# A change to a kernel

A Trainium2 kernel in Tile. Each change is traced through the code before it is run; then its result is given, and at the end why.

## The inputs

From the reference program:

~~~python
D_MODEL = 1024
BATCH = 1
SEQ = 512
DEPTH = 1
N_MIXERS = 2
EXPAND = 2
BRANCH = EXPAND * D_MODEL
EPS = 1e-6
DA_HEAD = 64
DA_HEADS = BRANCH // (2 * DA_HEAD)
DA_VDIM = 2 * DA_HEAD
Q_BLOCK = 128
S5_GROUP = 16
S5_GROUPS = BRANCH // S5_GROUP
S5_STATE = 64
S5_CHUNK = 128
DT_MIN = 1e-3
DT_MAX = 1e-1
POOL_WINDOWS = (2, 4, 8, 16)
POOL_GROUPS = len(POOL_WINDOWS)
POOL_GROUP_DIM = D_MODEL // 8
POOL_WIDTH = POOL_GROUPS * POOL_GROUP_DIM
DN_HEAD_DIM = 128
DN_HEADS = D_MODEL // 128
DN_WIDTH = DN_HEADS * DN_HEAD_DIM
CONV_WIDTH = 4
CHUNK = 64
FFN_HIDDEN = ((8 * D_MODEL // 3) + 127) // 128 * 128
N_SUBLAYERS = 3
RMS_EPS = 1e-6
L2_EPS = 1e-6
MIX_IN_SIZES = (POOL_WIDTH, DN_WIDTH, DN_WIDTH, DN_WIDTH, DN_WIDTH, DN_HEADS, DN_HEADS, D_MODEL, D_MODEL)
MIX_IN_WIDTH = int(sum(MIX_IN_SIZES))
MIX_IN_SPLITS = tuple(int(s) for s in np.cumsum(MIX_IN_SIZES)[:-1])
_drawn_inputs = setup_inputs
def setup_inputs(seed=0):
    out = dict(first_inputs(seed))
    for name, value in second_inputs(seed + 1).items():
        if name != "x":
            out[name + "_2"] = value
    return out
def setup_inputs(seed=0):
    import zlib
    import numpy as np
    out = dict(_drawn_inputs(seed))
    spreads = {}
    factors = {'l0_norm_g': 3.021,
     'l0_q_norm_g': 5.514,
     'l0_k_norm_g': 7.018,
     'l0_lam_q1': 200.0,
     'l0_lam_k2': 3.317,
     'l0_head_norm_g': 5.757,
     'ada_b_2': 7.054,
     'norm_g_2': 3.883,
     'a_log_2': 3.242,
     'dn_norm_g_2': 23.126,
     'pool_scale_2': 12.499}
    for name, (base, spread) in spreads.items():
        noise = np.random.default_rng([zlib.crc32(name.encode()), seed]).standard_normal(out[name].shape)
        drawn = base * np.exp(spread * noise) if base else spread * noise
        out[name] = __import__('jax').numpy.asarray(drawn.astype(out[name].dtype))
    for name, factor in factors.items():
        out[name] = (out[name] * factor).astype(out[name].dtype)
    return out
~~~

## The kernel

This version passes the check below. Parts that the changes do not touch are left out, as marked.

~~~python
import math
import heapq
from contextlib import ExitStack
import concourse.bass as bass
import concourse.tile as tile
from concourse import mybir
from concourse._compat import with_exitstack
F32 = mybir.dt.float32
F32R = mybir.dt.float32r
AF = mybir.ActivationFunctionType
ALU = mybir.AluOpType
AX = mybir.AxisListType
P = 128
S = 512
NT = S // P
D = 1024
KD = D // P
EPS = 1e-6
NEG = -3.0e38
DA_HEADS = 16
BRANCH = 2048
LAM0 = 0.8 - 0.6
SLOPES = [2.0 ** (-8.0 * (i + 1) / DA_HEADS) for i in range(DA_HEADS)]
FFN = 2816
KF = FFN // P
SLOTS = 61
PRIO = 300
DL = dict(ada=25.0, qk=10.0, p0=10.0, wt=6.0, o=14.0, U=10.0, hn=8.0, lev=3.5, ch=2.2, cs=20.0, po=8.0, pr=18.0, T=3.0, hi=0, pairs=1)
ORDER = ("M1", "M4", "M6", "M7", "M5", "M2", "M3")
AHEAD = {"M6": ("M2",)}
TOTAL = [80, 80, 80, 60]
EXTRA = [4, 0, 0, 0, 0, 0, 0, 0]
class Net:
    def __init__(self, ctx, tc, a):
        self.tc, self.nc, self.a = tc, tc.nc, a
        nc = self.nc
        pool = lambda name, bufs=1, **k: ctx.enter_context(tc.tile_pool(name=name, bufs=bufs, **k))
        self.const = pool("const")
        self.hp = pool("hp")
        self.wp = pool("wp", 4)
        self.wk = pool("wk", SLOTS)
        self.sp = pool("sp", 4)
        self.dram = pool("dram", 1, space=bass.MemoryType.DRAM)
        self.ps = pool("ps", 1, space=bass.MemoryType.PSUM)
        self.now, self.seq, self.tasks = 0.0, 0, []
        self.mod, self.ada_queue, self.ada_busy, self.scratch, self.early = {}, [], False, None, []
        self.ident = self.const.tile([P, P], F32, name="ident")
        self.mhalf = self.const.tile([P, 8], F32, name="mhalf")
        nc.vector.memset(self.mhalf, -0.5)
        self.x = [None] * NT
    def later(self, delay, fn):
        heapq.heappush(self.tasks, (self.now + delay, self.seq, fn))
        self.seq += 1
    def spend(self, us):
        self.now += us
        while self.tasks and self.tasks[0][0] <= self.now:
            self.run(heapq.heappop(self.tasks)[2])
    def run_until(self, cond):
        while not cond():
            due, _, fn = heapq.heappop(self.tasks)
            self.now = max(self.now, due)
            self.run(fn)
    def run(self, fn):
        if DL["hi"]:
            with self.tc.high_priority(offset=DL["hi"]):
                fn()
        else:
            fn()
    def mm(self, out, a, b, start=True, stop=True, onto=False):
        self.nc.tensor.matmul(out, a, b, start=start, stop=stop, skip_group_check=onto)
        n = math.prod(b.shape[1:])
        self.now += 0.00167 * n if b.dtype == F32 else max(0.107, 0.00042 * n)
    def mm3(self, out, a, b, first, last, onto=False):
        self.mm(out, a[0], b[0], first, False, onto)
        self.mm(out, a[0], b[1], False, False, onto)
        self.mm(out, a[1], b[0], False, last, onto)
    def transpose4(self, out, src):
        for j in range(4):
            self.nc.tensor.transpose(out[:, j * P:(j + 1) * P], src(j), self.ident)
            self.now += 0.11
    def bank(self, name):
        return self.ps.tile([P, 512], F32, tag="b", name=name, bufs=8)
    def tile(self, name, dt=F32):
        return self.wk.tile([P, 512], dt, tag="w", name=name)
    def split(self, hi, lo, src):
        return (self.nc.scalar.copy(hi, src),
                self.nc.vector.tensor_tensor(lo, src, hi.bitcast(F32), op=ALU.subtract))
    def raw_w(self, src, kk, nn):
        raw = self.wp.tile([P, kk, nn], F32, tag="raw", name="raw", bufs=3)
        self.nc.sync.dma_start(raw, src.rearrange("(k p) n -> p k n", p=P))
        return raw
    def load_w(self, src, kk, nn):
        if self.early:
            return self.early.pop(0)
        return self.split_w(self.raw_w(src, kk, nn))
    def split_w(self, raw, pin=False):
        _, kk, nn = raw.shape
        hi = self.wp.tile([P, kk, nn], F32R, tag="whi", name="whi")
        lo = self.wp.tile([P, kk, nn], F32R, tag="wlo", name="wlo")
        ins = self.split(hi, lo, raw)
        if pin:
            for i in ins:
                self.tc.keep_in_program_order(i)
        return hi, lo
    def bcast(self, dst, row, eng=None):
        (eng or self.nc.gpsimd).dma_start(dst, row.unsqueeze(0).broadcast_to([P, row.shape[0]]))
    def load_x(self, t):
        self.x[t] = [self.tile("x") for _ in range(2)]
        for i in range(2):
            self.nc.sync.dma_start(self.x[t][i], self.a["x"][0, t * P:(t + 1) * P, i * 512:i * 512 + 512])
    def gemm_tok(self, act, kt, w, evict, tail=0, before=None):
        banks = {}
        ng = kt // 2
        def part(g, wt, t):
            if t not in banks:
                banks[t] = self.bank("acc")
            for j in range(2):
                k = 2 * g + j
                self.mm3(banks[t], act(k, t), (wt[0][:, j, :], wt[1][:, j, :]), k == 0, k == kt - 1)
                self.spend(0)
            if g == ng - 1:
                evict(t, banks[t])
        load = lambda g: self.load_w(w[g * 256:(g + 1) * 256, :], 2, 512)
        if ng <= 4 and not tail and DL["pairs"]:
            wts = [load(g) for g in range(ng)]
            for t0 in (0, 2):
                for g in range(ng):
                    for t in (t0, t0 + 1):
                        part(g, wts[g], t)
            return
        for g in range(ng - tail):
            wt = load(g)
            for t in range(NT):
                part(g, wt, t)
        if tail:
            wts = [load(g) for g in range(ng - tail, ng)]
            for t in range(NT):
                if before:
                    before(t)
                for i, wt in enumerate(wts):
                    part(ng - tail + i, wt, t)
    def gemm_feat(self, w, evict):
        banks = [self.bank("acc") for _ in range(2)]
        for g in range(2):
            hi, lo = self.load_w(w[g * 512:(g + 1) * 512, :], 4, 256)
            for n in range(2):
                for j in range(4):
                    k = 4 * g + j
                    c = slice(n * P, (n + 1) * P)
                    self.mm3(banks[n], (hi[:, j, c], lo[:, j, c]), self.hmov(k), k == 0, k == KD - 1)
                    self.spend(0)
                if g == 1:
                    evict(n, banks[n])
    def gemm_col(self, w, kt, mov, evict):
        hi, lo = self.load_w(w, kt, P)
        b = self.bank("acc")
        for k in range(kt):
            self.mm3(b, (hi[:, k, :], lo[:, k, :]), mov(k), k == 0, k == kt - 1)
            self.spend(0)
        evict(b)
    def gemm_quad(self, sta, evicts):
        banks = [self.bank("acc") for _ in range(4)]
        for half in range(2):
            self.run_until(lambda: self.ready >= 2 * half + 2)
            c = slice(256 * half, 256 * half + 256)
            for n in range(4):
                for k in range(KD):
                    self.mm3(banks[n][:, c], sta[n](k), tuple(h[:, k, c] for h in self.hT), k == 0, k == KD - 1)
                    self.spend(0)
                if half:
                    evicts[n](banks[n])
    MOVING = dict(M1="B11", M2="B21", M3="B22", M4="T4", M5="T1", M6="T2", M7="T3")
    PLACE = dict(M1=(0, 0), M2=(0, 0), M6=(1, 0), M7=(1, 1), M4=(2, 0), M5=(2, 1), M3=(2, 1))
    def quarter(self, src):
        if self.half is None:
            self.half = [self.wp.tile([P, 8, P], F32R, tag=n, name=n) for n in ("whi", "wlo")]
            hi, lo = (x[:, 0:4] for x in self.half)
        else:
            hi, lo = (x[:, 4:8] for x in self.half)
            self.half = None
        self.split(hi, lo, src)
        return hi, lo
    def fast_load(self, w):
        nc = self.nc
        raw = [self.wp.tile([P, 4, 256], F32, tag="raw", name="raw", bufs=3) for _ in range(2)]
        for g in range(2):
            nc.sync.dma_start(raw[g], w[g * 512:(g + 1) * 512, :].rearrange("(k p) n -> p k n", p=P))
        a11, a21, a12, a22 = (raw[i][:, :, c:c + P] for i in range(2) for c in (0, P))
        S1, S2, S3, S4 = (self.tile(f"S{i + 1}").rearrange("p (k n) -> p k n", k=4) for i in range(4))
        sub = lambda o, x, y, op=ALU.subtract, e=nc.vector: e.tensor_tensor(o, x, y, op=op)
        sub(S3, a11, a21, e=nc.gpsimd)
        sub(S1, a21, a22, ALU.add, nc.gpsimd)
        sub(S2, S1, a11)
        sub(S4, a12, S2, e=nc.gpsimd)
        return dict(M1=a11, M2=a12, M3=S4, M4=a22, M5=S1, M6=S2, M7=S3)
    def fast_feat(self, jobs):
        nc = self.nc
        self.half = None
        st = []
        two = lambda x: x.rearrange("p (b n) -> p b n", b=2)
        twice = lambda x: x.unsqueeze(1).broadcast_to([P, 2, 256])
        def load(i):
            st.append(dict(w=self.fast_load(jobs[i][0]), banks={}, st={}))
        def mul(i, m):
            d, need = st[i], self.MOVING[m]
            b, half = self.PLACE[m]
            if b not in d["banks"]:
                d["banks"][b] = self.bank("acc")
            out = d["banks"][b][:, 256 * half:256 * half + 256]
            self.run_until(lambda: self.parts.get(need, 0) >= 2)
            for x in AHEAD.get(m, ()) + (m,):
                if x not in d["st"]:
                    d["st"][x] = self.quarter(d["w"][x])
            hi, lo = d["st"][m]
            onto = m in ("M2", "M3")
            for k in range(4):
                self.mm3(out, (hi[:, k, :], lo[:, k, :]), self.quads[need](k), k == 0 and not onto, k == 3, onto)
                self.spend(0)
        def ends(i, m):
            d, bk = st[i], st[i]["banks"]
            add = lambda o, x, y: nc.vector.tensor_tensor(o, x, y, op=ALU.add)
            if m == "M1":
                d["u"], d["d0"], d["d1"] = self.tile("u"), self.tile("d0"), self.tile("d1")
                nc.scalar.copy(d["u"][:, :256], bk[0][:, :256])
            elif m == "M6":
                add(d["u"][:, 256:], d["u"][:, :256], bk[1][:, :256])
            elif m == "M7":
                add(d["u"][:, :256], d["u"][:, 256:], bk[1][:, 256:])
            elif m == "M5":
                add(two(d["d1"]), twice(d["u"][:, :256]), two(bk[2]))
            elif m == "M3":
                add(d["d0"][:, 256:], d["u"][:, 256:], bk[2][:, 256:])
                jobs[i][1](bk[0][:, :256], d["d0"], d["d1"])
        for q in self.late:
            self.later(0.2, lambda q=q: q[3](*q[:3]))
        for i in range(len(jobs)):
            load(i)
            for m in ORDER:
                mul(i, m)
                ends(i, m)
    def hact(self, k, t):
        return tuple(h[:, k, t * P:(t + 1) * P] for h in self.hT)
    def hmov(self, k):
        return self.hT[0][:, k, :], self.hT[1][:, k, :]
    def rstd(self, ssq, n, count):
        nc = self.nc
        ms = self.sp.tile([P, 8], F32, tag="ms", name="ms")
        nc.vector.tensor_scalar(ms[:, :n], ssq, 1.0 / count, EPS, op0=ALU.mult, op1=ALU.add)
        r = self.sp.tile([P, 8], F32, tag="rs", name="rs")
        nc.gpsimd.tensor_tensor(r[:, :n], ms[:, :n], self.mhalf[:, :n], op=ALU.pow)
        return r[:, :n]
    def norm_start(self, gain, shift, quads=False):
        self.scratch = None
        self.hT = [self.hp.tile([P, KD, S], F32R, tag=f"hT{i}", name=f"hT{i}") for i in range(2)]
        self.gain, self.shift, self.ready = gain, shift, 0
        if not quads:
            return self.norm_tile
        self.parts, self.rows_, self.quads, self.extra, self.late = {}, {}, {}, {}, []
        self.inside = dict(B11=(0, 0), B21=(4, 0), B12=(0, 256), B22=(4, 256), T1=(0, 256))
        for q, (k0, c) in self.inside.items():
            self.quads[q] = lambda k, k0=k0, c=c: tuple(h[:, k0 + k, c:c + 256] for h in self.hT)
        for q in ("T3", "T2", "T4"):
            x = [[self.tile(q, F32R).rearrange("p (k n) -> p k n", k=2) for _ in range(2)] for _ in range(2)]
            self.extra[q] = x
            self.quads[q] = lambda k, x=x: tuple(h[k // 2][:, k % 2, :] for h in x)
        return self.quad_tile
    def norm_reset(self):
        self.ssq = [self.sp.tile([P, 2], F32, tag="ssq", name="ssq") for _ in range(NT)]
    def norm_half(self, t, half):
        self.nc.scalar.activation(self.tile("tmp"), self.x[t][half], AF.Square,
                                  accum_out=self.ssq[t][:, half:half + 1])
    def norm_rstd(self, t):
        s = self.ssq[t]
        self.nc.vector.tensor_tensor(s[:, 0:1], s[:, 0:1], s[:, 1:2], op=ALU.add)
        return self.rstd(s[:, 0:1], 1, D)
    def norm_rows(self, t, r, half):
        nc = self.nc
        h = self.tile("hn")
        nc.vector.scalar_tensor_tensor(h, self.x[t][half], r, self.gain[half], op0=ALU.mult, op1=ALU.mult)
        if self.shift is not None:
            (nc.gpsimd if half else nc.vector).tensor_tensor(h, h, self.shift[half], op=ALU.add)
        return h
    def norm_tile(self, t, delay=None):
        delay = DL["hn"] if delay is None else delay
        r = self.norm_rstd(t)
        for half in range(2):
            h = self.norm_rows(t, r, half)
            def go(half=half, h=h):
                b = self.bank("sc")
                self.transpose4(b, lambda j: h[:, j * P:(j + 1) * P])
                ks = slice(4 * half, 4 * half + 4)
                ts_ = slice(t * P, (t + 1) * P)
                with self.tc.high_priority(offset=PRIO):
                    self.split(self.hT[0][:, ks, ts_], self.hT[1][:, ks, ts_], b.rearrange("p (k n) -> p k n", k=4))
                self.ready += half
            self.later(delay + 1.3 * half, go)
    def quad_tile(self, t):
        nc = self.nc
        r = self.norm_rstd(t)
        h0, h1 = (self.norm_rows(t, r, half) for half in range(2))
        def go(q, h, t):
            b = self.bank("sc")
            self.transpose4(b, lambda j: h[:, j * P:(j + 1) * P])
            c = slice(t % 2 * P, t % 2 * P + P)
            b4 = b.rearrange("p (k n) -> p k n", k=4)
            with self.tc.high_priority(offset=PRIO):
                if q in ("T2", "T3", "T4"):
                    hi, lo = self.extra[q]
                    for i in range(2):
                        self.split(hi[i][:, :, c], lo[i][:, :, c], b4[:, 2 * i:2 * i + 2])
                else:
                    k0, c0 = self.inside[q]
                    cs = slice(c0 + c.start, c0 + c.stop)
                    self.split(self.hT[0][:, k0:k0 + 4, cs], self.hT[1][:, k0:k0 + 4, cs], b4)
            self.parts[q] = self.parts.get(q, 0) + 1
            self.ready += q in ("B21", "B22")
        if t < 2:
            self.rows_[t] = h0, h1
            parts = (("B11", h0), ("B21", h1))
        else:
            p0, p1 = self.rows_[t - 2]
            T = {q: self.tile(q) for q in ("T1", "T2", "T3", "T4")}
            sub = lambda o, x, y, e=nc.vector: e.tensor_tensor(T[o], x, y, op=ALU.subtract)
            sub("T3", h1, h0, nc.gpsimd)
            sub("T1", h0, p0)
            sub("T2", h1, T["T1"])
            sub("T4", p1, T["T2"])
            parts = [("B12", h0), ("B22", h1)] + [(q, T[q]) for q in ("T3", "T2", "T4")]
            self.late.append(("T1", T["T1"], t, go))
        for i, (q, h) in enumerate(parts):
            self.later(DL["hn"] + 1.3 * i + (DL["T"] if q[0] == "T" else 0), lambda q=q, h=h: go(q, h, t))
    def gated_add(self, gate, squares, then=None):
        nc = self.nc
        def evict(half, t, bank):
            if half and then:
                with self.tc.high_priority(offset=PRIO):
                    finish(half, t, bank)
                    then(t)
            else:
                finish(half, t, bank)
        def finish(half, t, bank):
            if gate is None:
                nc.vector.tensor_tensor(self.x[t][half], bank, self.x[t][half], op=ALU.add)
            else:
                tmp = self.tile("tmp")
                nc.vector.tensor_tensor(tmp, bank, gate[half], op=ALU.mult)
                nc.vector.tensor_tensor(self.x[t][half], self.x[t][half], tmp, op=ALU.add)
            if squares:
                self.norm_half(t, half)
        return evict
    def ada_init(self):
        nc = self.nc
        self.silu_c = self.const.tile([P, KD], F32, name="silu_c")
        e = self.sp.tile([P, KD], F32, tag="ms", name="ec")
        nc.scalar.activation(e, self.cols[:, 3:11], AF.Exp, scale=-1.0)
        nc.vector.tensor_scalar(e, e, 1.0, None, op0=ALU.add)
        nc.vector.reciprocal(e, e)
        nc.vector.tensor_tensor(self.silu_c, self.cols[:, 3:11], e, op=ALU.mult)
        self.ones = self.const.tile([P, P], F32R, name="ones")
        nc.vector.tensor_scalar(self.ones, self.ident, 0.0, 1.0, op0=ALU.mult, op1=ALU.add)
    def ada(self, s, kind, step, scratch=False):
        nc, a = self.nc, self.a
        dst = self.mod[s, kind] = [None, None]
        if scratch:
            if self.scratch is None:
                self.scratch = [self.hp.tile([P, KD, S], dt, tag=f"hT{i}", name=f"ada{i}") for i, dt in ((0, F32), (1, F32R))]
                self.turn = {}
            sc = self.scratch
        def tile_(name, dt=F32, places=None):
            if not scratch:
                return self.tile(name, dt)
            n = self.turn[name] = self.turn.get(name, -1) + 1
            return sc[0 if dt == F32 else 1][:, places[n % len(places)], :]
        def one(k, half, acc):
            c0 = s * 3 * D + kind * D + half * 512
# ... lines 376 to 385 left out
            ab = self.tile("ab")
            self.bcast(ab, a["ada_b_2"][0, c0:c0 + 512])
            gb = None
            if kind == 1:
                gb = tile_("gb", places=(4, 5))
                self.bcast(gb, a["norm_g_2"][0, s, half * 512:half * 512 + 512])
            hi, lo = tile_("ahi", F32R, (0, 1)), tile_("alo", F32R, (2, 3))
            self.split(hi, lo, acc)
            self.later(DL["ada"], lambda: go(half, hi, lo, ab, gb))
            if half == 0:
                self.later(step, lambda: one(0, 1, None))
            else:
                self.ada_busy = False
                self.later(step, self.ada_next)
        def go(half, hi, lo, ab, gb):
            b = self.bank("sc")
            self.mm(b, self.ones, hi, True, False)
            self.mm(b, self.ones, lo, False, True)
            nc.vector.tensor_tensor(ab, b, ab, op=ALU.add)
            if kind == 1:
                nc.vector.scalar_tensor_tensor(ab, ab, 1.0, gb, op0=ALU.add, op1=ALU.mult)
            if kind == 2 and s != 1:
                nc.vector.tensor_scalar(ab, ab, 0.5, None, op0=ALU.mult)
            dst[half] = ab
        self.ada_queue.append(lambda: one(0, 0, None))
        self.ada_next()
    def ada_next(self):
        if self.ada_queue and not self.ada_busy:
            self.ada_busy = True
            self.ada_queue.pop(0)()
    def ada_wait(self, *need):
        self.run_until(lambda: all(self.mod[n][1] is not None for n in need))
    def attention_layer(self):
        nc, a, sp = self.nc, self.a, self.sp
        small = lambda name, n=1: self.const.tile([P, n], F32, name=name)
# ... lines 421 to 423 left out
        for t in range(NT):
            self.load_x(t)
            if t < 3:
                raws.append(self.raw_w(w[t * 256:t * 256 + 256, 0:512], 2, 512))
            if t == 0:
                nc.sync.dma_start(self.ident, a["k_ident"])
                gain = [self.tile("gain") for _ in range(2)]
# ... lines 431 to 435 left out
            self.norm_tile(t, 2.6 * t)
            if t < len(raws):
                early.append(self.split_w(raws[t], True))
        self.early = early
        d3 = self.tile("d3")
# ... lines 441 to 456 left out
        q_, k_, v_, z_, o_, og_, av_ = {}, {}, {}, {}, {}, {}, {}
        done = dict(attn=-1, og=0)
        def qk(g, which, tail=0):
            dst = [[self.tile("qkT", F32R) for _ in range(4)] for _ in range(2)]
            los = [self.tile("qkl", F32R) for _ in range(4)]
# ... lines 462 to 464 left out
            def across(out, src):
                nc.sync.dma_start(out.bitcast(F32), src.bitcast(F32))
            def evict(t, bank):
                raw = self.tile("qraw")
                nc.scalar.copy(raw, bank)
                sq = self.tile("sq")
                nc.scalar.activation(sq, raw, AF.Square)
                ss = sp.tile([P, 8], F32, tag="ss8", name="ss8")
                nc.vector.tensor_reduce(ss, sq.rearrange("p (h d) -> p h d", d=64), axis=AX.X, op=ALU.add)
                r = self.rstd(ss, 8, 64)
                r3 = raw.rearrange("p (h d) -> p h d", d=64)
                nc.gpsimd.tensor_tensor(r3, r3, r.unsqueeze(2).broadcast_to([P, 8, 64]), op=ALU.mult)
                self.later(DL["qk"] + 1.5 * t, lambda: trans(t, raw))
            def trans(t, raw):
                b = self.bank("tr")
# ... lines 480 to 502 left out
        def vg(g):
            v_[g] = [self.tile("v") for _ in range(NT)]
            self.gemm_tok(self.hact, KD, w[:, 2 * BRANCH + g * 512:2 * BRANCH + g * 512 + 512],
                          lambda t, bank: nc.scalar.copy(v_[g][t], bank))
        def zg(g):
            z = [self.tile("z") for _ in range(4)]
            for i in range(2):
                c0 = 3 * BRANCH + g * 512 + i * 256
                self.gemm_feat(w[:, c0:c0 + 256], lambda n, bank: nc.scalar.copy(z[2 * i + n], bank))
            for t in z:
                nc.scalar.activation(t, t, AF.Silu)
            z_[g] = z
            for i in range(4):
                if 4 * g + i in o_:
                    self.later(2.0 + 1.5 * i, lambda h=4 * g + i: og(h))
        def attn(g, total):
            step = [total / 4 * f for f in (0.13, 0.20, 0.29, 0.38)]
            def head(h):
                bias = self.tile("bias")
                nc.scalar.mul(bias, d3, SLOPES[h])
                st = sp.tile([P, 2, NT], F32, tag="st", name="st")
                rs = sp.tile([P, 2, NT], F32, tag="rsum", name="rsum")
                unit(h, 0, bias, st, rs)
            def unit(h, b, bias, st, rs):
                L = P * (b + 1)
                (qs, _), (ks, kl) = q_[g], k_[g]
                hs = slice(h % 4 * P, h % 4 * P + P)
                W = max(L, 256)
                mx = sp.tile([P, 2], F32, tag="mx", name="mx")
                p_ = []
                for m in range(2):
# ... lines 534 to 537 left out
                    pt = self.tile(f"p{m}")
                    nc.vector.tensor_tensor_reduce(pt[:, :L], s[:, :L], bias[:, S - L:], scale=1.0, scalar=NEG,
                                                   op0=ALU.add, op1=ALU.max, accum_out=mx[:, m:m + 1])
                    p_.append(pt)
                nc.vector.tensor_scalar(mx, mx, -1.0, None, op0=ALU.mult)
                for m in range(2):
                    nc.scalar.activation(p_[m][:, :L], p_[m][:, :L], AF.Exp, bias=mx[:, m:m + 1],
                                         accum_out=st[:, m, b:b + 1])
                nc.vector.reciprocal(rs[:, :, b], st[:, :, b])
                co = sp.tile([P, 1], F32, tag="co", name="co")
                nc.vector.scalar_tensor_tensor(co, st[:, 0, b:b + 1], nlam, rs[:, 1, b:b + 1], op0=ALU.mult, op1=ALU.mult)
                nc.vector.scalar_tensor_tensor(p_[0][:, :L], p_[1][:, :L], co, p_[0][:, :L], op0=ALU.mult, op1=ALU.add)
                self.later(DL["p0"] + b, lambda: trans(h, b, p_[0], rs))
                if b < NT - 1:
                    self.later(step[b], lambda: unit(h, b + 1, bias, st, rs))
                elif h % 4 < 3:
                    self.later(step[b], lambda: head(h + 1))
            def trans(h, b, p0, rs):
                tr = self.bank("tr")
                for c in range(b + 1):
                    nc.tensor.transpose(tr[:, c * P:(c + 1) * P], p0[:, c * P:(c + 1) * P], self.ident)
                    self.now += 0.11
                wt = self.tile("wt")
                nc.scalar.copy(wt[:, :P * (b + 1)], tr[:, :P * (b + 1)])
                self.later(DL["wt"], lambda: weigh(h, b, wt, rs))
            def weigh(h, b, wt, rs):
                if b == 0:
                    av_[h] = self.bank("av")
                av = av_[h]
                for c in range(b + 1):
                    self.mm(av[:, b * P:(b + 1) * P], wt[:, c * P:(c + 1) * P], v_[g][c][:, h % 4 * P:(h % 4 + 1) * P], c == 0, c == b)
                if b < NT - 1:
                    return
                o = self.tile("o")
# ... lines 572 to 574 left out
                sq = self.tile("sq")
                nc.scalar.activation(sq, o, AF.Square)
                ss = sp.tile([P, NT], F32, tag="ss4", name="ss4")
# ... lines 578 to 581 left out
                if g in z_:
                    self.later(DL["o"], lambda: og(h))
                if h % 4 == 3:
                    done["attn"] = g
            head(4 * g)
        def og(h):
            tr = self.bank("tr")
            self.transpose4(tr, lambda b: o_[h][:, b * P:(b + 1) * P])
            f = self.tile("ogf")
            nc.vector.scalar_tensor_tensor(f, tr, hg, z_[h // 4][h % 4], op0=ALU.mult, op1=ALU.mult)
            og_[h] = (self.tile("oghi", F32R), self.tile("oglo", F32R))
            self.split(*og_[h], f)
            done["og"] += 1
        def wo(g, ng=1, then=None):
            act = lambda k, t: tuple(o[:, t * P:(t + 1) * P] for o in og_[4 * g + k])
            need = lambda t: self.run_until(lambda: done["og"] >= 4 * (g + ng))
            if ng == 1:
                need(0)
            for half in range(2):
                ev = self.gated_add(None, then, self.lazily(then) if half and then else None)
                cs = slice(half * 512, half * 512 + 512)
                self.gemm_tok(act, 4 * ng, a["l0_w_out"][g * 512:(g + ng) * 512, cs], lambda t, b: ev(half, t, b),
                              2 * ng if half and then else 2 * (ng - 1), need)
        def attn_done(g):
            self.run_until(lambda: done["attn"] >= g)
        qk(0, 0, 4)
        qk(0, 1)
        self.ada_init()
        vg(0)
        attn(0, TOTAL[0])
        zg(0)
        self.ada(0, 0, 6)
        qk(1, 0)
        qk(1, 1)
        vg(1)
        attn_done(0)
        attn(1, TOTAL[1])
        zg(1)
        self.ada(0, 1, 6)
        qk(2, 0)
        qk(2, 1)
        vg(2)
        attn_done(1)
# ... lines 625 to 627 left out
        wo(0)
        qk(3, 0)
        qk(3, 1)
        vg(3)
        attn_done(2)
        attn(3, TOTAL[3])
        self.ada(0, 2, 3)
        wo(1)
        zg(2)
# ... lines 637 to 639 left out
    def ffn(self, s, win, wout, nxt):
        nc = self.nc
        sg, gT, gs = {}, {}, {}
        def gate(i):
            def done(bank, d0, d1):
                for o, d in ((d0[:, :256], bank), (d1, d1), (d0[:, 256:], d0[:, 256:])):
                    nc.scalar.activation(o, d, AF.Silu)
                sg[i] = d0, d1
            return done
        def up(i):
            def done(bank, *d):
                c = slice(0, 256), slice(256, 512)
                nc.vector.tensor_tensor(d[0][:, c[0]], bank, sg[i][0][:, c[0]], op=ALU.mult)
                nc.gpsimd.tensor_tensor(d[1], d[1], sg[i][1], op=ALU.mult)
                nc.gpsimd.tensor_tensor(d[0][:, c[1]], d[0][:, c[1]], sg[i][0][:, c[1]], op=ALU.mult)
                for n in range(2):
                    gT[2 * i + n] = d[n]
            return done
        if s == 2:
            self.ada(2, 2, 3.0)
        wts = [self.load_w(win[g * 512:(g + 1) * 512, c0:c0 + 256], 4, 256) for c0 in (0, FFN) for g in range(2)]
        sta = lambda n: lambda k: tuple(x[:, k % 4, n % 2 * P:n % 2 * P + P] for x in wts[n // 2 * 2 + k // 4])
        first = [self.tile("d0") for _ in range(2)]
        sg[0] = first
        def ev_up(n, bank):
            gT[n] = sg[0][n]
            nc.vector.tensor_tensor(gT[n], bank, gT[n], op=ALU.mult)
# ... lines 667 to 671 left out
        def act(k, t):
            if k not in gs:
                gs[k] = self.tile("gs", F32R), self.tile("gs", F32R)
                self.split(*gs[k], gT[k])
            return tuple(g[:, t * P:(t + 1) * P] for g in gs[k])
        if s == 0:
            self.ada(1, 0, 2.5, True)
            self.ada(1, 1, 2.5, True)
        self.ada_wait((s, 2))
        self.norm_reset()
# ... lines 682 to 684 left out
    def lazily(self, make):
        fn = []
        def call(t):
            if not fn:
                fn.append(make())
            fn[0](t)
        return call
    def next_norm(self, s):
        self.ada_wait((s, 0), (s, 1))
        return self.norm_start(self.mod[s, 1], self.mod[s, 0], s != 1)
    def mixer(self):
        nc, a, sp = self.nc, self.a, self.sp
        H = 8
        win = a["mix_w_in_2"][0]
        C = self.const
        sl = lambda t: slice(t * P, (t + 1) * P)
        ch = lambda x: x.rearrange("p (t n) -> p t n", t=NT)
        bc4 = lambda x: x.unsqueeze(2).broadcast_to([P, NT, P])
        small = lambda name, n=NT: sp.tile([P, n], F32, tag=f"sm{n}", name=name, bufs=24 if n == NT else 4)
        cst = self.tile("cst")
# ... lines 705 to 711 left out
        Q_ = [self.tile(f"Q{i}") for i in range(3)]
        for q in Q_:
            nc.gpsimd.memset(q, 0.0)
        G = lambda name: C.tile([P, H, NT], F32, name=name)
        beta, gc, egc = G("beta"), G("gc"), G("egc")
        gdram = self.dram.tile([H, S], F32, name="gdram")
        fl = lambda x: x.rearrange("p h t -> p (h t)")
        st = {"gates": False, "qkv": -1, "delta": -1, "og": 0}
        def ev_ba(bank):
            ba = self.tile("ba")
            nc.scalar.copy(ba[:16], bank[:16, :])
            self.later(1.5, lambda: ba_trans(ba))
        def ba_trans(ba):
# ... lines 725 to 729 left out
            work = self.tile("gwork")
# ... lines 731 to 753 left out
            def cumsum():
                cs = self.bank("sc")
                self.mm(cs[:, :32], tri, fl(y))
                nc.vector.tensor_copy(fl(gc), cs[:, :32])
                nc.scalar.activation(egc, gc, AF.Exp)
                self.later(1.0, rows)
            def rows():
                tr2 = self.bank("sc")
                nc.tensor.transpose(tr2[:32, :P], fl(gc), self.ident)
                gt = self.tile("gt")
                nc.vector.tensor_copy(gt[:32, :P], tr2[:32, :P])
                nc.gpsimd.dma_start(gdram.rearrange("h (t n) -> (h t) n", n=P), gt[:32, :P])
                st["gates"] = True
            self.later(DL["cs"], cumsum)
        conv_out = {}
        def ev_conv(n):
            def ev(bank):
                r = self.tile("cvr")
                nc.scalar.copy(r, bank)
                y = self.tile("cvy")
                nc.scalar.activation(y, bank, AF.Copy, scale=cw[:, 3, n:n + 1])
                for j in (1, 2, 3):
                    nc.vector.scalar_tensor_tensor(y[:, j:], r[:, :S - j], cw[:, 3 - j, n:n + 1], y[:, j:],
                                                   op0=ALU.mult, op1=ALU.add)
                nc.scalar.activation(y, y, AF.Silu)
                conv_out[n] = y
            return ev
        def conv(n):
            self.gemm_col(win[:, 512 + n * P:512 + (n + 1) * P], KD, self.hmov, ev_conv(n))
        def mm4(out, a_, b_, t0=0, cols=lambda x: x):
            for t in range(t0, NT):
                self.mm(cols(out[:, sl(t)]), a_[:, sl(t)], cols(b_[:, sl(t)]))
        def delta(h):
            yq, yk, yv = conv_out[h], conv_out[8 + h], conv_out[16 + h]
            d = {}
            def decays():
                row = self.tile("row")
                self.bcast(row, gdram[h], nc.gpsimd)
                E, ET, er = self.tile("E"), self.tile("ET"), self.tile("er")
                nc.vector.tensor_tensor(ch(E), ch(row), bc4(gc[:, h, :]), op=ALU.subtract)
                ekd = small("ekd")
                nc.vector.tensor_tensor(ekd, ch(row)[:, :, P - 1], gc[:, h, :], op=ALU.subtract)
                nc.gpsimd.affine_select(ch(ET), ch(E), [[0, NT], [1, P]], ALU.is_ge, NEG, base=0, channel_multiplier=-1)
                nc.gpsimd.affine_select(ch(E), ch(E), [[0, NT], [-1, P]], ALU.is_gt, -NEG, base=0, channel_multiplier=1)
                egl = small("egl")
                d.update(E=E, ET=ET, qd=er, egl=egl, ekd=ekd)
                self.later(4.0, lambda: exps(row, E, ET, er, egl, ekd))
            def exps(row, E, ET, er, egl, ekd):
                nc.scalar.activation(er, row, AF.Exp)
                nc.scalar.activation(egl, ch(row)[:, :, P - 1], AF.Exp)
                nc.scalar.activation(ekd, ekd, AF.Exp)
                nc.scalar.activation(ET, ET, AF.Exp)
                nc.scalar.activation(E, E, AF.Exp, scale=-1.0)
                nc.vector.tensor_tensor(er, yq, er, op=ALU.mult)
            def products():
# ... lines 809 to 811 left out
                kt = self.tile("kt")
                nc.scalar.copy(kt, trk)
                sq = self.tile("sq")
                nc.scalar.activation(sq, trk, AF.Square)
                nc.vector.tensor_reduce(ssq[:, NT:], ch(sq), axis=AX.X, op=ALU.add)
                trq = self.bank("sc")
                self.transpose4(trq, lambda t: yq[:, sl(t)])
                sq = self.tile("sq")
                nc.scalar.activation(sq, trq, AF.Square)
                nc.vector.tensor_reduce(ssq[:, 0:NT], ch(sq), axis=AX.X, op=ALU.add)
                nc.vector.tensor_scalar(ssq, ssq, EPS, None, op0=ALU.add)
                r = small("rqk", 2 * NT)
# ... lines 824 to 833 left out
            def products2():
# ... lines 835 to 839 left out
                substitution()
                qk = self.bank("sc")
                mm4(qk, yk, yq)
                nc.vector.tensor_tensor(ET, qk, ET, op=ALU.mult)
                kd = self.tile("kd")
                nc.vector.tensor_tensor(ch(kd), ch(kt), bc4(d["ekd"]), op=ALU.mult)
                nc.vector.tensor_tensor(ch(kt), ch(kt), bc4(d["bB"]), op=ALU.mult)
                d["kd"] = kd
                self.later(2.0, values)
            def values():
                trv = self.bank("sc")
                self.transpose4(trv, lambda t: yv[:, sl(t)])
                vb = self.tile("vb")
                for t in range(NT):
                    nc.scalar.activation(vb[:, sl(t)], trv[:, sl(t)], AF.Copy, scale=d["bv"][:, t:t + 1])
                d["vb"] = vb
            def substitution():
                A = d["E"]
                tmp = self.tile("abd")
                nc.vector.tensor_tensor(ch(tmp), ch(A), bmask.unsqueeze(1).broadcast_to([P, NT, P]), op=ALU.mult)
                Ac = sp.tile([P, NT, 16], F32, tag="Ac", name="Ac", bufs=1)
                nc.vector.tensor_reduce(Ac, tmp.rearrange("p (t b j) -> p t j b", t=NT, b=8), axis=AX.X, op=ALU.add)
                La = [self.tile("La").rearrange("p (i t j) -> p i t j", i=8, t=NT) for _ in range(2)]
                xs = sp.tile([P, NT, 16], F32, tag="xs", name="xs", bufs=1)
                pr = sp.tile([P, NT, 16], F32, tag="pr", name="pr", bufs=1)
                nc.vector.tensor_copy(xs, delta0.unsqueeze(1).broadcast_to([P, NT, 16]))
                def shuffles(i0):
                    for i in range(max(i0, 1), i0 + 4):
                        nc.vector.stream_shuffle(La[i // 8][:, i % 8], Ac, [i] * 16 + [16 + i] * 16)
                    self.later(0.7, (lambda: shuffles(i0 + 4)) if i0 < 12 else (lambda: solve(0)))
                def solve(j0):
                    for j in range(j0, min(j0 + 3, 15)):
                        for i0, i1, L in ((j + 1, 8, La[0]), (max(j + 1, 8), 16, La[1])):
                            if i0 < i1:
                                o8 = i0 // 8 * 8
                                nc.vector.tensor_tensor(pr[:, :, i0:i1], L[:, i0 - o8:i1 - o8, :, j].rearrange("p i t -> p t i"),
                                                        xs[:, :, j:j + 1].broadcast_to([P, NT, i1 - i0]), op=ALU.mult)
                        nc.vector.tensor_tensor(xs[:, :, j + 1:], xs[:, :, j + 1:], pr[:, :, j + 1:], op=ALU.subtract)
                    self.later(0.7, (lambda: solve(j0 + 3)) if j0 < 12 else expand)
                def expand():
                    U = self.tile("U")
                    b8 = lambda x, n: x.unsqueeze(n).broadcast_to([P, NT, 8, 16])
                    nc.vector.tensor_tensor(U.rearrange("p (t b i) -> p t b i", t=NT, b=8), b8(xs, 2),
                                            b8(bmask.rearrange("p (b i) -> p b i", b=8), 1), op=ALU.mult)
                    d["U"] = U
                    self.later(DL["U"], lambda: inverse(0))
                self.later(2.0, lambda: shuffles(0))
            def inverse(lev):
                s = 16 << lev
                odd = lambda x: x.rearrange("p (u two s) -> p u two s", two=2, s=s)[:, :, 1, :]
                A, U, Q = d["E"], d["U"], Q_[lev]
                qp = self.bank("sc")
                mm4(qp, A, U, cols=odd)
                na = 4 // (1 << lev)
                msk = mq[lev].rearrange("p (a s) -> p a s", s=s).unsqueeze(1).broadcast_to([P, NT, na, s])
                v4 = lambda x: x.rearrange("p (t a two s) -> p t a two s", t=NT, two=2, s=s)[:, :, :, 1, :]
                nc.vector.tensor_tensor(v4(Q), v4(qp), msk, op=ALU.mult)
                xp = self.bank("sc")
                self.transpose4(xp, lambda t: U[:, sl(t)])
                X = self.tile("X")
                nc.scalar.copy(X, xp)
                def second():
                    up = self.bank("sc")
                    mm4(up, X, Q, cols=odd)
                    nc.vector.tensor_tensor(odd(U), odd(U), odd(up), op=ALU.subtract)
                    self.later(DL["lev"], (lambda: inverse(lev + 1)) if lev < 2 else weights)
                self.later(DL["lev"], second)
            def weights():
                wp_ = self.bank("sc")
                mm4(wp_, d["kt"], d["U"], 1)
                wT = self.tile("wT")
                nc.scalar.mul(wT[:, P:], wp_[:, P:], -1.0)
                d["wT"] = wT
                d["ob"] = self.bank("acc")
                self.later(DL["lev"], lambda: chunk(0, None))
            def chunk(t, S_):
                vp = self.bank("tr")
                self.mm(vp[:, :P], d["U"][:, sl(t)], d["vb"][:, sl(t)], True, t == 0)
                if t:
                    self.mm(vp[:, :P], d["wT"][:, sl(t)], S_, False, True)
                vn = sp.tile([P, P], F32, tag="vn", name="vn", bufs=2)
                nc.scalar.copy(vn, vp[:, :P])
                self.later(DL["ch"], lambda: chunk2(t, S_, vn))
            def chunk2(t, S_, vn):
                ob = d["ob"]
# ... lines 925 to 927 left out
                if t < NT - 1:
                    up = self.bank("av")
                    self.mm(up[:, :P], d["kd"][:, sl(t)], vn)
                    nS = sp.tile([P, P], F32, tag="S", name="S", bufs=2)
                    if t:
                        nc.vector.scalar_tensor_tensor(nS, S_, d["egl"][:, t:t + 1], up[:, :P], op0=ALU.mult, op1=ALU.add)
                    else:
                        nc.vector.tensor_copy(nS, up[:, :P])
                    self.later(DL["ch"], lambda: chunk(t + 1, nS))
                else:
                    finish()
            def finish():
                o = self.tile("o")
                nc.scalar.copy(o, d["ob"])
                sq = self.tile("sq")
                nc.scalar.activation(sq, o, AF.Square)
                so, rs = small("so"), d["rqs"]
                nc.vector.tensor_reduce(so, ch(sq), axis=AX.X, op=ALU.add)
                nc.vector.tensor_tensor(so, so, rs, op=ALU.mult)
                nc.vector.tensor_tensor(so, so, rs, op=ALU.mult)
                r = self.rstd(so, NT, P)
                nc.gpsimd.tensor_tensor(rs, rs, r, op=ALU.mult)
                nc.gpsimd.tensor_tensor(ch(o), ch(o), bc4(rs), op=ALU.mult)
                st["delta"] = h
                self.later(DL["o"], lambda: gate(o))
            def gate(o):
                tr = self.bank("sc")
                self.transpose4(tr, lambda t: o[:, sl(t)])
                nc.vector.scalar_tensor_tensor(og_[h], tr, dng, og_[h], op0=ALU.mult, op1=ALU.mult)
                st["og"] += 1
            self.later(0.0, decays)
            self.later(7.0, products)
        og_ = {}
        def zcol(h):
            og_[h] = self.tile("z")
            self.gemm_col(win[:, 3584 + h * P:3584 + (h + 1) * P], KD, self.hmov,
                          lambda bank: nc.scalar.activation(og_[h], bank, AF.Silu))
        yT, m1 = {}, {}
        def pool_branch(g):
            W = 16
            s0 = self.tile("xp")
            self.gemm_col(win[:, g * P:(g + 1) * P], KD, self.hmov, lambda bank: nc.scalar.copy(s0, bank))
            cur = s0
            for i in range(g + 1):
                nx = self.tile("xw")
# ... lines 973 to 976 left out
            po = self.tile("po")
            rcnt = rcnt_[:, 16 * g:16 * g + 16]
            nc.vector.tensor_tensor(po[:, :W], cur[:, :W], rcnt, op=ALU.mult)
            nc.vector.tensor_tensor(po[:, :W], po[:, :W], s0[:, :W], op=ALU.subtract)
            nc.vector.scalar_tensor_tensor(po[:, W:], cur[:, W:], 2.0 ** -(g + 1), s0[:, W:], op0=ALU.mult, op1=ALU.subtract)
            pw = self.tile("pw")[:, :P]
            nc.gpsimd.dma_start(pw, a["pool_w_2"][0, g])
            def go():
                b = self.bank("av")
                self.mm(b, pw, po)
                nc.vector.tensor_scalar(po, b, psc[:, g:g + 1], None, op0=ALU.mult)
                yT[g] = (self.tile("yT", F32R), self.tile("yT", F32R))
                self.split(*yT[g], po)
            self.later(DL["po"], go)
        def gcol(n):
            m1[n] = self.tile("m1")
            self.gemm_col(win[:, 4624 + n * P:4624 + (n + 1) * P], KD, self.hmov,
                          lambda bank: nc.scalar.activation(m1[n], bank, AF.Sigmoid))
        def yacol(n):
            self.gemm_col(a["pool_proj_2"][0, :, n * P:(n + 1) * P], 4, lambda k: yT[k],
                          lambda bank: nc.vector.tensor_tensor(m1[n], bank, m1[n], op=ALU.mult))
# ... lines 998 to 1002 left out
        def scol(n):
            sg[n] = self.tile("sg")
            c0 = 5648 + n * P
            self.gemm_col(win[:, c0:c0 + P], KD, self.hmov, lambda bank: nc.scalar.activation(sg[n], bank, AF.Sigmoid))
# ... lines 1007 to 1009 left out
        for h in range(H):
# ... lines 1011 to 1016 left out
            if h == 0:
                self.run_until(lambda: st["gates"])
            self.later(DL["pr"], lambda h=h: delta(h))
        for f in rest[:-KD]:
            f()
        self.ada(1, 2, 2.5)
        self.ada(2, 0, 2.5)
        self.ada(2, 1, 2.5)
        for f in rest[-KD:]:
            f()
        for n in range(KD):
            yacol(n)
        self.run_until(lambda: st["og"] == H)
        oT = [self.hp.tile([P, KD, S], F32R, tag=f"hT{i}", name=f"oT{i}") for i in range(2)]
        for h in range(H):
            self.split(oT[0][:, h, :], oT[1][:, h, :], og_[h])
        mT = {}
        for n in range(KD):
            def ev(bank):
                nc.vector.tensor_tensor(sg[n], bank, sg[n], op=ALU.mult)
                nc.vector.tensor_tensor(sg[n], sg[n], m1[n], op=ALU.add)
                mT[n] = (self.tile("mT", F32R), self.tile("mT", F32R))
                self.split(*mT[n], sg[n])
# ... lines 1040 to 1047 left out
    def final(self, out):
        nc = self.nc
        gain = [self.tile("gain") for _ in range(2)]
        for i in range(2):
            self.bcast(gain[i], self.a["final_g_2"][i * 512:i * 512 + 512])
        self.gain, self.shift = gain, None
        def store(t):
            r = self.norm_rstd(t)
            for half in range(2):
                h = self.norm_rows(t, r, half)
                nc.sync.dma_start(out[0, t * P:(t + 1) * P, half * 512:half * 512 + 512], h)
        return store
@with_exitstack
def tile_kernel(ctx, tc, out, **a):
    net = Net(ctx, tc, a)
    with tc.manual_schedule(engines={tc.nc.tensor.engine}):
        net.attention_layer()
        net.ffn(0, a["ffn1_w_in_2"][0], a["ffn1_w_out_2"][0], lambda: net.next_norm(1))
        net.mixer()
        net.ffn(2, a["ffn2_w_in_2"][0], a["ffn2_w_out_2"][0], lambda: net.final(out))
_INS = [
# ... lines 1069 to 1071 left out
_ROWS = ["l0_lam_q1", "l0_lam_k1", "l0_lam_q2", "l0_lam_k2", "a_log_2", "dt_bias_2"]
_SMALL = _ROWS + ["l0_q_norm_g", "l0_k_norm_g", "l0_head_norm_g", "c_2", "conv_w_2", "dn_norm_g_2", "pool_scale_2"]
def constants():
# ... lines 1075 to 1077 left out
    d = p + (S - P) - np.arange(S)[None, :]
    def pairs(s):
        m = (p // s % 2 == 0) & (f // s == p // s + 1)
        return m.reshape(P, -1, 2, s)[:, :, 1, :].reshape(P, 64)
    c = {
        "k_ident": p == f,
        "k_d3": np.where(d >= 0, -d, NEG),
        "k_mix": np.concatenate([p <= f, p // 16 == f // 16] + [pairs(s) for s in (16, 32, 64)], 1),
    }
    return {n: np.ascontiguousarray(v.astype(np.float32)) for n, v in c.items()}
def packed(inputs):
# ... lines 1089 to 1092 left out
    cols = [
        np.tile(g["l0_q_norm_g"], 2)[:, None], np.tile(g["l0_k_norm_g"], 2)[:, None], g["l0_head_norm_g"][:, None],
# ... lines 1095 to 1100 left out
def kernel(**inputs):
# ... lines 1102 to 1106 left out
    data = {n: np.ascontiguousarray(inputs[n]) for n in _INS}
    data.update(constants())
    data.update(packed(inputs))
    for n, v in data.items():
        arrays[f"in_{n}_dram"] = v
        aps[n] = nc.dram_tensor(f"in_{n}_dram", v.shape, mybir.dt.from_np(v.dtype), kind="ExternalInput").ap()
    out = nc.dram_tensor("out_0_dram", (1, S, D), F32, kind="ExternalOutput").ap()
# ... lines 1114 to 1118 left out
~~~

## The check

Each version is built for the chip and then run in the instruction-level simulator with its race detector on. The run must end, and the outputs must be finite and agree with the reference within bounds. A version can fail by a data race, a semaphore race, a deadlock, NaN or inf, wrong values, a read of memory that it has not written, or a refusal by the build. The simulator fills memory that was never written with NaN and refuses most reads of bytes that still belong to an earlier tile. Tile gives a tile its slot at its first write; tiles of one tag take their slots in the order in which the code first writes them, while other ready work may be reordered; a deadlock over slots is found when the kernel is built.

## Change 1, to the kernel above

~~~diff
--- before.py
+++ after.py
@@ -25,8 +25,8 @@
 KF = FFN // P
 SLOTS = 61
 PRIO = 300
-DL = dict(ada=25.0, qk=10.0, p0=10.0, wt=6.0, o=14.0, U=10.0, hn=8.0, lev=3.5, ch=2.2, cs=20.0, po=8.0, pr=18.0, T=3.0, hi=0, pairs=1)
-ORDER = ("M1", "M4", "M6", "M7", "M5", "M2", "M3")
+DL = dict(ada=25.0, qk=10.0, p0=10.0, wt=6.0, o=14.0, U=10.0, hn=8.0, lev=3.5, ch=2.2, cs=20.0, po=8.0, pr=18.0, T=3.0, hi=0, pairs=1, la=1)
+ORDER = ["M1", "M4", "M7", "M6", "M5", "M2", "M3"]
 AHEAD = {"M6": ("M2",)}
 TOTAL = [80, 80, 80, 60]
 EXTRA = [4, 0, 0, 0, 0, 0, 0, 0]
@@ -200,7 +200,7 @@
         two = lambda x: x.rearrange("p (b n) -> p b n", b=2)
         twice = lambda x: x.unsqueeze(1).broadcast_to([P, 2, 256])
         def load(i):
-            st.append(dict(w=self.fast_load(jobs[i][0]), banks={}, st={}))
+            st.append(dict(w=self.fast_load(jobs[i][0]), banks={}, st={}, n=set()))
         def mul(i, m):
             d, need = st[i], self.MOVING[m]
             b, half = self.PLACE[m]
@@ -222,9 +222,9 @@
             if m == "M1":
                 d["u"], d["d0"], d["d1"] = self.tile("u"), self.tile("d0"), self.tile("d1")
                 nc.scalar.copy(d["u"][:, :256], bk[0][:, :256])
-            elif m == "M6":
+            d["n"].add(m)
+            if m in ("M6", "M7") and {"M6", "M7"} <= d["n"]:
                 add(d["u"][:, 256:], d["u"][:, :256], bk[1][:, :256])
-            elif m == "M7":
                 add(d["u"][:, :256], d["u"][:, 256:], bk[1][:, 256:])
             elif m == "M5":
                 add(two(d["d1"]), twice(d["u"][:, :256]), two(bk[2]))
@@ -233,9 +233,11 @@
                 jobs[i][1](bk[0][:, :256], d["d0"], d["d1"])
         for q in self.late:
             self.later(0.2, lambda q=q: q[3](*q[:3]))
+        load(0)
         for i in range(len(jobs)):
-            load(i)
-            for m in ORDER:
+            for n, m in enumerate(ORDER):
+                if n == DL["la"] and i + 1 < len(jobs):
+                    load(i + 1)
                 mul(i, m)
                 ends(i, m)
     def hact(self, k, t):
~~~

### Trace

1. The hunks, in diff order.
 - `DL` gains `la=1`. `ORDER` becomes a list with M7 before M6. `AHEAD` is untouched.
 - `load` adds an empty set `n` to each job's dict.
 - `ends`: the two adds into `u` (halves 256: and :256, from bank index 1) now sit under one condition, `m in ("M6", "M7") and {"M6", "M7"} <= d["n"]`.
 - The loop: `load(0)` moves ahead of the loop, and `load(i + 1)` runs at `n == 1`, before `mul(i, "M4")`. It touches tag `raw` (3 slots, two tiles a job) and tag `w` (61 slots, four S tiles a job).

2. The branches of `ends`. With M1 the first `if` writes `u`, then `d["n"].add(m)` runs, and the second chain matches nothing. M4 matches nothing. For M7 the set is {M1, M4, M7}, so the condition is false and the `elif` arms for M5 and M3 are false too. At M6 both names are present and both adds run: `u[256:] = u[:256] + bk[1][:256]`, then `u[:256] = u[256:] + bk[1][256:]`. That gives M1+M6 and M1+M6+M7, as in the old code. M5 follows and reads `u[:256]`; M3 reads `u[256:]`. The values are the same.

3. Bank index 1. Both groups call `mm3` with `k == 0 and not onto`, so both start with the flag that clears written-bits. M7 now fills columns 256:512 first; M6 then starts in columns 0:256 of the same bank and clears the bits of M7's half. Does that damage M7? The Trainium skill's PSUM page says `first_mm` clears the bits and not the data, over the whole 2 KiB bank. M7's last matmul has already been issued, PE matmuls complete in program order, and nothing later accumulates into M7's half. Its data stays until the vector add reads it.

4. Banks 0 and 2. M1 goes to (0,0); M2 accumulates there with `onto`, and nothing in between starts another group in bank 0. M4 (2,0) precedes M5 (2,1), whose start clears M4's bits after M4 is complete. M3 accumulates on M5's columns, whose bits M5 has set. `d1` is read from bank 2 at M5's end, before M3 in code order, and Tile orders the overlap. Bank index 1 is now created at M7 rather than M6: `if b not in d["banks"]` covers either name. There are still three `acc` banks a job.

5. Moving operands. M7 needs T3, M6 T2, M4 T4, M5 T1. Each `mul` calls `self.run_until(lambda: self.parts.get(need, 0) >= 2)`, so the swap only changes which parts are awaited first. T3, T2 and T4 are queued in `quad_tile`, and T1 by the `self.late` loop, which still precedes the job loop. None of these tasks waits on a later `mul`.

6. The `raw` ring, three slots. Job 0 takes r0 and r1. The views are a11, a21 in r0 and a12, a22 in r1. Readers of r0: S3, S1, S2 and M1's quarter. Readers of r1: S1, S4, M4's quarter and M2's quarter. At i=0, n=1, `load(1)` takes r2 in the free slot and r3, which needs one to be freed. All readers of r0 have been traced, including M1's quarter at n=0, so r3 can follow r0. r1 stays held until M2's quarter, made at M6 through `AHEAD`. Does any of those later readers of r1 depend on r3? M4's and M2's quarters need only r1 and a `whi`/`wlo` slot, so there is no cycle.

7. A middle trip, i=1, n=1: `load(2)` takes r4 and r5. Of job 0's tiles only r1 can be left, and M4's and M2's quarters have already read it; r4 follows it. r5 follows r2, whose last reader, M1's quarter of job 1, was traced at n=0. The same holds with each further job. On the last job `i + 1 < len(jobs)` is false, so nothing is loaded out of range, and each `st[i]` is appended before `mul(i, ...)` uses it: `st` has entry 0 before the loop and entry i+1 from trip i.

8. The `whi`/`wlo` ring, four slots, two quarters to a tile. Job 0 makes quarters in the order M1,M4 | M7,M2 | M6,M5 | M3 and M1 of job 1. Job 1 goes on with M4,M7 | M2,M6 | M5,M3. The fifth tile (M4 of job 1) needs the first one freed, whose readers are the M1 and M4 matmuls of job 0, far earlier on PE. The sixth can take the slot of the M6,M5 tile, whose last use is M5 of job 0, also earlier. Since `quarter` is called only from `mul`, the early load leaves `self.half` alone. At the first job the slots hold the four `wts` pairs of the quad stage, whose matmuls would have to come first anyway; that call is in the lines left out.

9. The `w` tag: do 61 slots hold the four extra S tiles? Near the end of the stage, if the remaining ten column pairs are taken as gate then up, the last gate job with the last up job loaded would hold 8 x, 12 quad tiles, 20 feature tiles, 3 for u/d0/d1, 8 S and 2 gate rows: 53. Early on there are 8 x, 12 quad, 4 T, 6 modulation, 2 first, 3 u/d and 8 S, 43, with room for some hn, tmp and ada tiles. The lines that make the job list and part of `ada` are left out, so the total is an estimate with about eight to spare.

10. A delayed first write is the subtle part of this tag. `d1` and `d0` are first written at M5 and M3, so job i+1's S tiles now come before them in tag order. Could S tiles of job 1 wait on something behind d1? Their inputs are r2 and r3; r3 waits for M1's quarter only, on Scalar and Vector. M3's matmul waits for d1's add, and d1 for the S tiles, which wait on neither. The chain ends at a DMA unless all 61 slots are full, which step 9 does not show.

11. Engines and operands. S3, S1 and S4 on GpSimd read and write SBUF only, as its lack of a PSUM path requires. The moved add has one PSUM input, `bk[1]`, and one SBUF input, within the Vector limit of one PSUM tensor input. Semaphores are Tile's own; none is placed by hand, and no wait was removed. Of the adds, only the one that used to stand between M6 and M7 moved, and Tile tracks bank 1's write-then-read.

12. Weighing. No fault follows from the printed lines. The riskiest new access is r3's DMA into the slot of r0 while job 0 is still running; it closes because `if n == DL["la"]` puts it after `mul(i, "M1")`, r0's last reader. The remaining doubt is slot pressure in tag `w` and the unseen part of `ada`. The forecast is that the version passes.

Verdict before the run: it passes the check (chance of passing: 87 in 100).

### Result

The version passed the check.

## Why change 1 passed

A near version read memory that it had not written, or went out of bounds:

~~~text
RuntimeError: Attempt to read data for sbuf tensor u_6625 (id: 1234) accessed memory that's potentially conflicting with
  - oghi_5636 (line 84, id: 1093)
~~~

From that version to this one:

~~~diff
--- before.py
+++ after.py
@@ -201,5 +201,5 @@
         twice = lambda x: x.unsqueeze(1).broadcast_to([P, 2, 256])
         def load(i):
-            st.append(dict(w=self.fast_load(jobs[i][0]), banks={}, st={}))
+            st.append(dict(w=self.fast_load(jobs[i][0]), banks={}, st={}, n=set()))
         def mul(i, m):
             d, need = st[i], self.MOVING[m]
@@ -223,7 +223,7 @@
                 d["u"], d["d0"], d["d1"] = self.tile("u"), self.tile("d0"), self.tile("d1")
                 nc.scalar.copy(d["u"][:, :256], bk[0][:, :256])
-            elif m == "M6":
+            d["n"].add(m)
+            if m in ("M6", "M7") and {"M6", "M7"} <= d["n"]:
                 add(d["u"][:, 256:], d["u"][:, :256], bk[1][:, :256])
-            elif m == "M7":
                 add(d["u"][:, :256], d["u"][:, 256:], bk[1][:, 256:])
             elif m == "M5":
~~~

The place that could most easily have broken is the second half of `u`. Only `u[:256]` is written at M1, by `nc.scalar.copy(d["u"][:, :256], bk[0][:, :256])`. `u[256:]` gets its first write from M6's add, and the add for M7 reads it. The new `ORDER` issues M7 before M6, so an arm that fires on M7 alone would read `u[256:]` unwritten.

The passing version holds because `if m in ("M6", "M7") and {"M6", "M7"} <= d["n"]:` is false at M7, whose set is {M1, M4, M7}. It is true at M6, where both adds run in the old order.

The near version lacks exactly that: it has separate `elif m == "M6"` and `elif m == "M7"` arms and no `n=set()`. Its message names a read of `u_6625` conflicting with `oghi_5636`. By the code the pair is M7's add, the only read of a part of `u` before its first write, and the bytes that an earlier `oghi` tile of the same tag `w` left there; the message does not name the instruction. The rule, that most reads of bytes still belonging to an earlier tile are refused, comes from the check, and the message shows this one refused.

Bank 1 is safe too: M6's start clears written-bits and not M7's finished data, as the PSUM page of the Trainium skill states.

On a chip. No chip run of this version is shown, and a pass in the simulator leaves that open.

The trace in hindsight. The forecast was right. Step 2 decided it: it found the condition false at M7 and both adds running at M6 in the old order. It did not spell out that M7 alone would read unwritten `u[256:]`, and step 12 named the `raw` slot of r3 as the riskiest access instead; the near version's failure was in `u`. One clause is too narrow: step 10 says that r3 waits for M1's quarter only, on Scalar and Vector, but S3, S1 and S2 of that job read r0 too, as step 6 lists, S3 and S1 on GpSimd; none of them waits on `d1`, so its conclusion stands. Step 9's total of 53 and its spare of about eight rested on an assumed job list and unseen lines of `ada`; the pass settles that the slots sufficed. It also settles step 10's open doubt about the later first write of `d1` and `d0`.

To carry over. When steps that fill one tile piecewise are reordered, list which step first writes each part of the tile and check that no reordered step reads a part before that write; a guard that waits for both steps must then run the adds in the writing order.
